# Hybrid gated convolution and linear recurrence block with a SwiGLU feed-forward

A Trainium2 kernel in Tile, and a series of changes to it. Each change is traced through the code, then its result is given.

The kernel normalises 512 tokens of width 1024, runs a gated depthwise convolution branch and a gated linear recurrence branch, mixes them, and applies a feed-forward network with residual adds. The operands of the weight matmuls are split into a rounded `F32R` high part and an `F32R` remainder, and three products are accumulated in PSUM. Most weights pass through `raws` and `hls` as numbered chunks that `weights` by default emits `AHEAD` = 4 chunks early, while `ORDER` interleaves the branches and `run_beside` fills in the convolution. `Sevenfold` and `ffn_seven` compute block products with seven multiplications, using weight sums that vector or GpSimd instructions prepare and mostly store in DRAM tiles. Semaphores are generated from tile accesses, and the `long`, `short`, `wsum` and PSUM tags recycle their slots once the last access of a tile is done.

## The inputs

The reference program's inputs, by name, type and shape:

~~~text
x: float32 [1, 512, 1024]
norm1_g: float32 [1, 1024]
w_in: float32 [1, 1024, 6656]
b_in: float32 [1, 6656]
conv_dw_w: float32 [1, 31, 1024]
conv_dw_b: float32 [1, 1024]
conv_ln_g: float32 [1, 1024]
conv_ln_b: float32 [1, 1024]
conv_w_out: float32 [1, 1024, 1024]
conv_b_out: float32 [1, 1024]
lru_conv_w: float32 [1, 4, 1280]
lru_conv_b: float32 [1, 1280]
lru_wa: float32 [1, 16, 80, 80]
lru_ba: float32 [1, 1280]
lru_wx: float32 [1, 16, 80, 80]
lru_bx: float32 [1, 1280]
lru_lambda: float32 [1, 1280]
lru_w_out: float32 [1, 1280, 1024]
w_mix_out: float32 [1, 1024, 1024]
norm2_g: float32 [1, 1024]
ffn_w1: float32 [1, 1024, 2816]
ffn_w3: float32 [1, 1024, 2816]
ffn_w2: float32 [1, 2816, 1024]
norm_f_g: float32 [1024]
~~~

## The kernel

This version passes the check below.

~~~python
from contextlib import ExitStack
import concourse.bass as bass
import concourse.tile as tile
from concourse import mybir
from concourse.masks import make_identity
from concourse._compat import with_exitstack
F32 = mybir.dt.float32
F32R = mybir.dt.float32r
AF = mybir.ActivationFunctionType
ALU = mybir.AluOpType
P = 128
T = 512
D = 1024
DC = 1024
DR = 1280
DF = 2816
KC = 31
KL = 4
EPS = 1e-6
LRU_C = 8.0
NH, HB = 16, 80
NT = T // P
ND = D // P
NR = DR // P
NF = DF // P
SLOTS, SHORT = 63, 5
RAW = 4
HL = 5
AHEAD = 4
WARM = 12
FEW, MANY = 32, 112
LAG = 12
SEVEN = (2, 3, 4, 5)
SUMS_AT, SUMS_STEP, SUMS_LAG, STORE_LAG = 4, 3, 2, 5
ROWS = [
    ("norm1_g", 8), ("b_in", 52), ("conv_dw_b", 8), ("conv_ln_g", 8), ("conv_ln_b", 8),
    ("conv_b_out", 8), ("lru_conv_b", 10), ("lru_ba", 10), ("lru_bx", 10),
    ("lru_lambda", 10), ("norm2_g", 8), ("lru_conv_w", 40),
    ("conv_dw_w", 248),
]
def gate_pieces():
    out = []
    for j in range(5):
        lo, hi = P * j, P * (j + 1)
        heads = range(lo // HB, (hi - 1) // HB + 1)
        main, runs, blocks, at = [], [], [], 0
        for h in heads:
            c0, c1 = max(lo, HB * h), min(hi, HB * (h + 1))
            main.append((c0 - lo, c1 - c0, c0 - lo, c1 - c0, h, c0 - HB * h, c0 - HB * h))
            for r0, r1 in ((HB * h, c0), (c1, HB * (h + 1))):
                if r1 > r0:
                    assert r0 // P == (r1 - 1) // P
                    runs.append((at, r1 - r0, r0 // P, r0 % P))
                    blocks.append((at, r1 - r0, c0 - lo, c1 - c0, h, r0 - HB * h, c0 - HB * h))
                    at += r1 - r0
        assert at == (112 if j % 2 else FEW)
        out.append((main, runs, blocks))
    return out
@with_exitstack
def tile_block(ctx, tc, a, out):
    nc = tc.nc
    pool = lambda name, bufs, **k: ctx.enter_context(tc.tile_pool(name=name, bufs=bufs, **k))
    consts = pool("consts", 1)
    raws = pool("raws", RAW)
    hls = pool("hls", HL)
    wsums = pool("wsums", 3)
    psum = pool("psum", 6, space=bass.MemoryType.PSUM)
    psum2 = pool("psum2", 2, space=bass.MemoryType.PSUM)
    def tiles(tag, bufs):
        p_ = pool(tag, bufs)
        return lambda name, dtype=F32: p_.tile([P, T], dtype, tag=tag, name=name)
    longt, shortt = tiles("long", SLOTS), tiles("short", SHORT)
    def pairt(name, dtype=F32R):
        return longt(f"{name}h", dtype), longt(f"{name}l", dtype)
    def bank(name):
        return psum.tile([P, T], F32, tag="mm", name=name)
    def bank2(name):
        return psum2.tile([P, T], F32, tag="cv", name=name)
    vec, act, pe, pool_e = nc.vector, nc.scalar, nc.tensor, nc.gpsimd
    newest = {}
    def sub(eng, o, x, y):
        return eng.tensor_tensor(out=o, in0=x, in1=y, op=ALU.subtract)
    def split_to(h, l, full, eng, copy=act.copy):
        copy(h, full)
        last = sub(eng, l, full, h.bitcast(F32))
        if eng is pool_e:
            newest["sub"] = last.ins
        return h, l
    def split(name, full, eng, p_=None, copy=act.copy):
        p_ = p_ or pairt(name)
        return split_to(*p_, full, eng, copy)
    chunks = []
    held = {}
    emitted = [0]
    def wchunk(key, src, kt, cols, where="hl", lo=pool_e, after=None):
        chunks.append((key, src, kt, cols, where, lo, after))
    def emit_chunk():
        key, src, kt, cols, where, lo, after = chunks[emitted[0]]
        emitted[0] += 1
        n = kt * cols
        raw = raws.tile([P, 1024], F32, tag="raw", name=f"raw_{key}")
        rv = raw[:, :n]
        if callable(src):
            src(raw)
        else:
            newest["load"] = nc.sync.dma_start(rv.rearrange("p (k n) -> p k n", k=kt), src).ins
        if where == "hl":
            hl = hls.tile([P, 2, 1024], F32R, tag="hl", name=f"hl_{key}")
            h, l = split_to(hl[:, 0, :n], hl[:, 1, :n], rv, lo)
            if after:
                after(rv, h)
            held[key] = (h.rearrange("p (k n) -> p k n", k=kt), l.rearrange("p (k n) -> p k n", k=kt))
        else:
            held[key] = [
                split_to(longt(f"{key}h{i}", F32R), longt(f"{key}l{i}", F32R), rv[:, i * T : (i + 1) * T], lo)
                for i in range(2)
            ]
    def emit_to(n):
        while emitted[0] < min(len(chunks), n):
            emit_chunk()
    def weights(key, ahead=AHEAD):
        i = next(i for i, c in enumerate(chunks) if c[0] == key)
        emit_to(i + 1 + ahead)
        return held.pop(key)
    w_in = a["w_in"][0].rearrange("(k p) n -> p k n", p=P)
    def w_in_chunk(m):
        wchunk(f"in{m}", w_in[:, :, m * P : (m + 1) * P], ND, P)
    GLU, RX, RG, GA, GB = 0, 16, 26, 36, 44
    pieces = gate_pieces()
    gate_view = lambda v: v.rearrange("p (g e n) -> p g e n", g=2, e=2)
    def gate_chunk(j):
        main, runs, blocks = pieces[j % 5]
        def load(raw):
            pool_e.memset(raw[:, :512], 0.0)
            v = gate_view(raw[:, :512])
            for gi, name in enumerate(("lru_wa", "lru_wx")):
                for ei, blk in ((0, main), (1, blocks)):
                    for r, nr, c, ncol, h, hr, hc in blk:
                        nc.sync.dma_start(v[r : r + nr, gi, ei, c : c + ncol], a[name][0, h + 8 * (j // 5), hr : hr + nr, hc : hc + ncol])
        def below(rv, h):
            if j % 5 % 2 == 0:
                x, y_ = (gate_view(v)[:, :, 1, :] for v in (rv, h))
                vec.tensor_copy(y_[FEW : 2 * FEW], x[:FEW])
                sub(pool_e, y_[2 * FEW : 3 * FEW], x[:FEW], y_[:FEW].bitcast(F32))
        wchunk(f"gate{j}", load, 1, 512, after=below)
    ORDER = """u0 u1 rx0 rx1 gb0 rx2 u2 g0 rx3 gb1 g1 u3 rx4 g2 gb2 r0 r1 u4 g3 rx5 rg0 g4 rx6 rg1 u5 r2 r3 g5 rx7
        gb3 rg2 rx8 g6 rg3 u6 r4 r5 rx9 g7 gb4 rg4 u7 g8 r6 r7 rg5 gb5 g9 rg6 gb6 r8 r9 rg7 gb7 ga0 rg8 ga1 rg9
        ga2 ga3 ga4 ga5 ga6 ga7""".split()
    ORDER = [(t.rstrip("0123456789"), int(t.lstrip("abcdefghijklmnopqrstuvwxyz"))) for t in ORDER]
    for kind, j in ORDER:
        if kind == "g":
            gate_chunk(j)
        elif kind == "u":
            w_in_chunk(GLU + j)
            w_in_chunk(GLU + 8 + j)
        elif kind != "r":
            w_in_chunk({"rx": RX, "rg": RG, "gb": GB, "ga": GA}[kind] + j)
    lru_out = a["lru_w_out"][0].rearrange("(k p) n -> p k n", p=P)
    for j in range(8):
        for hf in range(2):
            wchunk(f"lo{j}_{hf}", lru_out[:, 5 * hf : 5 * hf + 5, j * P : (j + 1) * P], 5, P, lo=vec)
    conv_out = a["conv_w_out"][0].rearrange("(k p) n -> p k n", p=P)
    for j in [0, 4, 1, 5, 2, 6, 3, 7]:
        wchunk(f"co{j}", conv_out[:, :, j * P : (j + 1) * P], ND, P, lo=vec)
    dram = ctx.enter_context(tc.tile_pool(name="dram", bufs=1, space=bass.MemoryType.DRAM))
    class Quartered:
        def __init__(self, name, w, kh, lo, parts=()):
            self.name, self.w, self.kh = name, w, kh
            self.parts = {n: [None] * kh for n in parts}
            self.sums = {(n, k): dram.tile([P, T], F32, tag=f"{name}{n}_{k}", name=f"{name}{n}_{k}") for n in ("t1", "t2", "t3", "t4") if n not in parts for k in range(kh)}
            self.at = {}
            def quarter(n, k):
                if n[0] == "t":
                    return self.sums[n, k][:, :]
                i, h = int(n[1]) - 1, int(n[2]) - 1
                return w[:, k + kh * i, h * T : (h + 1) * T]
            def chunk(key, of):
                def load(raw_t):
                    for i, q in enumerate(of):
                        nc.sync.dma_start(raw_t[:, i * T : (i + 1) * T], quarter(*q))
                for i, q in enumerate(of):
                    self.at[q] = (f"{name}{key}", i)
                wchunk(f"{name}{key}", load, len(of), T, lo=lo)
            for p_ in (("b11", "t1", "b21"), ("t2", "t3", "b22"), ("t4",)):
                p_ = [n for n in p_ if n not in parts]
                for k in range(kh):
                    if len(p_) % 2 and k % 2 == 0:
                        chunk(f"{p_[-1]}_{k}", [(p_[-1], i) for i in (k, k + 1) if i < kh])
                    if len(p_) > 1:
                        chunk(f"{p_[0]}_{k}", [(n, k) for n in p_[:2]])
        def order(self):
            return [j for k in range(self.kh) for j in (k, k + self.kh)]
        def get(self, k, *names, ahead=AHEAD):
            out = []
            for n in names:
                if n in self.parts:
                    out.append(self.parts[n][k])
                    continue
                key, i = self.at[n, k]
                if key not in self.loaded:
                    self.loaded[key] = weights(key, ahead)
                h, l = self.loaded[key]
                out.append((h[:, i, :], l[:, i, :]))
            return out
        loaded = {}
        def make_sums(self, k):
            q = [raws.tile([P, 1024], F32, tag="raw", name=f"{self.name}ws{k}_{i}") for i in range(2)]
            for i, v in enumerate(q):
                nc.sync.dma_start(v, self.w[:, k + self.kh * i, :])
            (q11, q12), (q21, q22) = ((v[:, :T], v[:, T:]) for v in q)
            sub(vec, q22, q22, q12)
            sub(vec, q12, q12, q11)
            vec.tensor_tensor(out=q11, in0=q22, in1=q11, op=ALU.add)
            sub(vec, q21, q21, q11)
            for n, v in (("t1", q12), ("t2", q11), ("t3", q22), ("t4", q21)):
                if n in self.parts:
                    self.parts[n][k] = split(f"{self.name}{n}{k}", v, vec)
                else:
                    nc.sync.dma_start(self.sums[n, k][:, :], v)
    mixq = Quartered("mx", a["w_mix_out"][0].rearrange("(k p) n -> p k n", p=P), ND // 2, vec, ("t1", "t4"))
    w1 = a["ffn_w1"][0].rearrange("(k p) n -> p k n", p=P)
    w3 = a["ffn_w3"][0].rearrange("(k p) n -> p k n", p=P)
    KF = NF // 2
    F_SUMS = ("t2", "t1", "t4", "t3")
    f_sums = {k: dram.tile([P, 4, 1024], F32, tag=f"fs{k}", name=f"fs{k}") for k in SEVEN}
    def f_quarter(n, k, w_, c0, c1):
        c, j = 4 * (int(n[1]) - 1), k + KF * (int(n[2]) - 1)
        return w_[:, c + c0 : c + c1, j * P : (j + 1) * P]
    def f_chunk(n, k):
        def load(raw_t):
            if n[0] == "t":
                nc.sync.dma_start(raw_t, f_sums[k][:, F_SUMS.index(n), :])
            else:
                for i, w_ in enumerate((w1, w3)):
                    nc.sync.dma_start(raw_t[:, i * T : (i + 1) * T].rearrange("p (k n) -> p k n", k=4), f_quarter(n, k, w_, 0, 4))
        wchunk(f"f{n}_{k}", load, 8, P, lo=vec)
    def make_f_sums():
        todo = [(k, i, c) for k in SEVEN for i in range(2) for c in (0, 2)]
        sums_due, stores_due = [], []
        n = 0
        while todo or sums_due or stores_due:
            if stores_due and emitted[0] >= stores_due[0][0]:
                stores_due.pop(0)[1]()
            if sums_due and n >= sums_due[0][0]:
                sums_due.pop(0)[1]()
            if todo and n >= SUMS_AT and (n - SUMS_AT) % SUMS_STEP == 0:
                k, i, c = todo.pop(0)
                raw = wsums.tile([P, 1024], F32, tag="wsum", name=f"fws{k}_{i}_{c}")
                q = [raw[:, 256 * m : 256 * m + 256] for m in range(4)]
                four = (w1, w3)[i].rearrange("p (h k) (e n) -> p h k e n", h=2, e=2)
                with tc.issue_after(newest["load"]):
                    for h in range(2):
                        nc.sync.dma_start(
                            raw[:, h * T : h * T + T].rearrange("p (e k n) -> p e k n", e=2, k=2),
                            four[:, h, c : c + 2, :, k * P : (k + 1) * P].rearrange("p k e n -> p e k n"),
                        )
                def sums(raw=raw, q=q, k=k, at=T * i + P * c):
                    q11, q12, q21, q22 = q
                    with tc.issue_after(newest["sub"]):
                        sub(pool_e, q22, q22, q12)
                        sub(pool_e, q12, q12, q11)
                        pool_e.tensor_tensor(out=q11, in0=q22, in1=q11, op=ALU.add)
                        sub(pool_e, q21, q21, q11)
                    def stores():
                        with tc.issue_after(newest["load"]):
                            nc.sync.dma_start(f_sums[k][:, :, at : at + 256], raw.rearrange("p (m n) -> p m n", m=4))
                    stores_due.append((emitted[0] + STORE_LAG, stores))
                sums_due.append((n + SUMS_LAG, sums))
            n += 1
            yield
    for k in range(KF):
        if k in SEVEN:
            for n in ("b11", "b21", "b22", "t2", "t1", "t3", "t4"):
                f_chunk(n, k)
        else:
            for j in (k, k + KF):
                wchunk(f"f1_{j}", w1[:, :, j * P : (j + 1) * P], ND, P, lo=vec)
                wchunk(f"f3_{j}", w3[:, :, j * P : (j + 1) * P], ND, P, lo=vec)
    outq = Quartered("o", a["ffn_w2"][0].rearrange("(k p) n -> p k n", p=P), NF // 2, vec)
    x2_kept = [[dram.tile([P, T], F32, tag=f"x2k{t}{h}", name=f"x2k{t}{h}") for h in range(2)] for t in range(NT)]
    n_rows = sum(n for _, n in ROWS)
    n_first = ROWS[0][1] + ROWS[1][1]
    par = consts.tile([P, n_rows], F32, name="par")
    row_at = lambda c: (0, c) if c < n_first else (1 + (c - n_first) // P, (c - n_first) % P)
    at, col, parts = 0, {}, []
    for name, n in ROWS:
        col[name] = at
        src = a[name]
        src = src.rearrange("l k (c p) -> (l k c) p", p=P) if len(src.shape) == 3 else src.rearrange("l (c p) -> (l c) p", p=P)
        done = 0
        while done < n:
            m = min(n - done, P - row_at(at + done)[1])
            parts.append((at + done, m, src[done : done + m, :]))
            done += m
        at += n
    rowt = [longt(f"rows{b}") for b in range(row_at(n_rows - 1)[0] + 1)]
    def load_rows(i):
        lo, m, src = parts[i]
        b, r = row_at(lo)
        nc.sync.dma_start(rowt[b][r : r + m, :P], src)
    x_nat = a["x"].rearrange("b (t p) d -> p (b t) d", p=P)
    xt = [[longt(f"x{t}{h}") for h in range(2)] for t in range(NT)]
    def load_x(t):
        for h in range(2):
            nc.sync.dma_start(xt[t][h], x_nat[:, t, h * T : (h + 1) * T])
    eps_t = consts.tile([P, 1], F32, name="eps_t")
    vec.memset(eps_t, EPS)
    warm = consts.tile([P, 1], F32, name="warm")
    act.activation(warm, eps_t, AF.Sqrt)
    ident = consts.tile([P, P], F32, name="ident")
    make_identity(nc, ident)
    ones = consts.tile([P, P], F32, name="ones")
    vec.memset(ones, 1.0)
    onesr = consts.tile([P, P], F32R, name="onesr")
    act.copy(onesr, ones)
    wp = bank2("warm")
    for _ in range(WARM):
        pe.matmul(wp[:, :P], ones, ones, start=True, stop=True)
    first = [i for i, (lo, _, _) in enumerate(parts) if lo < n_first]
    load_x(0)
    load_x(1)
    for i in first:
        load_rows(i)
    def rows_turned(c0, c1):
        pt = bank2(f"par_ps{c0}")
        for c in range(c0, c1, P):
            m = min(P, c1 - c)
            pe.transpose(pt[:, c - c0 : c - c0 + m], rowt[row_at(c)[0]][:m, :P], ident[:m, :m])
        vec.tensor_copy(par[:, c0:c1], pt[:, : c1 - c0])
    def pc(name, i):
        return par[:, col[name] + i : col[name] + i + 1]
    def mm3(ps, ws, xs, lo_last=False):
        n = 3 * len(ws)
        i = 0
        three = [((wh, xh), (wh, xl), (wl, xh)) for (wh, wl), (xh, xl) in zip(ws, xs)]
        if lo_last:
            three = [q[:2] for q in three] + [q[2:] for q in three]
        for l, r in (q for qs in three for q in qs):
            pe.matmul(ps, l, r, start=i == 0, stop=i == n - 1)
            i += 1
    def w_tiles(key, kt, ahead=AHEAD):
        h, l = weights(key, ahead)
        return [(h[:, k, :], l[:, k, :]) for k in range(kt)]
    stats = consts.tile([P, 3 * NT, 3], F32, name="stats")
    n_stats = [0]
    def rstd_begin(half, junk):
        i = n_stats[0]
        n_stats[0] += 1
        ss, r = stats[:, i, :2], stats[:, i, 2:3]
        act.activation(junk, half, AF.Square, accum_out=ss[:, 0:1])
        vec.tensor_scalar(out=ss[:, 0:1], in0=ss[:, 0:1], scalar1=1.0 / D, scalar2=EPS, op0=ALU.mult, op1=ALU.add)
        return ss, r
    def rstd_end(begun, half, junk):
        ss, r = begun
        act.activation(junk, half, AF.Square, accum_out=ss[:, 1:2])
        act.activation(r, ss[:, 1:2], AF.Sqrt, scale=1.0 / D, bias=ss[:, 0:1])
        vec.reciprocal(r, r)
        return r
    def rstd_of(halves, junk, between=None):
        begun = rstd_begin(halves[0], junk[0])
        if between:
            between()
        return rstd_end(begun, halves[1], junk[1])
    def turn_half(name, rows, gname, dest, hf, bk, some=range(ND)):
        cs = slice(hf * 256, hf * 256 + 256)
        for c in some:
            ps = bk[c % len(bk)](f"{name}{hf}{c}")
            for t in range(2):
                src = rows[2 * hf + t][c // 4][:, (c % 4) * P : (c % 4 + 1) * P]
                pe.transpose(ps[:, t * P : (t + 1) * P], src, ident)
            g = pc(gname, c)
            h, l = (v[:, cs] for v in dest[c])
            act.activation(h, ps[:, :256], AF.Copy, scale=g)
            last = vec.scalar_tensor_tensor(out=l, in0=ps[:, :256], scalar=g, in1=h.bitcast(F32), op0=ALU.mult, op1=ALU.subtract)
        return last.ins
    def parts_of(pair_tiles, cs=slice(0, T)):
        return [(h[:, cs], l[:, cs]) for h, l in pair_tiles]
    h1p = [pairt(f"h1{c}") for c in range(ND)]
    def norm1_rows(t):
        junk = [shortt(f"n1j{t}{h}") for h in range(2)]
        r = rstd_of(xt[t], junk)
        for h in range(2):
            vec.tensor_scalar(out=xt[t][h], in0=xt[t][h], scalar1=r, scalar2=None, op0=ALU.mult)
    HALVES = [slice(0, 256), slice(256, 512)]
    EARLY = 2
    EARLY_IN = [(GLU + j + 8 * o) for j in range(EARLY) for o in range(2)]
    early = []
    def early_mm(i, hf):
        m = EARLY_IN[i]
        if hf == 0:
            early.append((m, w_tiles(f"in{m}", ND, 0), bank(f"z{m}")))
        _, ws, ps = early[i]
        mm3(ps[:, HALVES[hf]], ws, parts_of(h1p, HALVES[hf]), lo_last=hf == 0)
    ET = mybir.EngineType
    with tc.manual_schedule(engines={ET.PE, ET.Activation, ET.DVE, ET.SP}):
        norm1_rows(0)
        norm1_rows(1)
        rows_turned(0, n_first)
        emit_to(1)
        turn_half("tx", xt, "norm1_g", h1p, 0, [bank, bank, bank, bank2])
        emit_to(2)
        load_x(2)
        load_x(3)
        norm1_rows(2)
        norm1_rows(3)
        emit_to(3)
        for i in range(len(parts)):
            if i not in first:
                load_rows(i)
        early_mm(0, 0)
        early_mm(1, 0)
        turn_half("tx", xt, "norm1_g", h1p, 1, [bank2, bank, bank])
        emit_to(4)
        early_mm(2, 0)
        early_mm(3, 0)
        rows_turned(n_first, n_rows)
        for i in range(4):
            early_mm(i, 1)
    h1 = parts_of(h1p)
    lam = par[:, col["lru_lambda"] : col["lru_lambda"] + NR]
    sm = consts.tile([P, 6, NR], F32, name="sm")
    ab, e, s, s2, po, c4 = (sm[:, i, :] for i in range(6))
    vec.tensor_scalar(out=e, in0=lam, scalar1=-1.0, scalar2=None, op0=ALU.mult)
    vec.tensor_tensor(out=ab, in0=lam, in1=e, op=ALU.max)
    vec.tensor_scalar(out=c4, in0=e, scalar1=0.0, scalar2=None, op0=ALU.max)
    act.activation(e, ab, AF.Exp, scale=-1.0)
    vec.tensor_scalar(out=s, in0=e, scalar1=2.0, scalar2=None, op0=ALU.add)
    vec.reciprocal(s, s)
    vec.tensor_tensor(out=s, in0=s, in1=e, op=ALU.mult)
    vec.tensor_tensor(out=s2, in0=s, in1=s, op=ALU.mult)
    n_terms = 9
    vec.tensor_scalar(out=po, in0=s2, scalar1=1.0 / (2 * n_terms - 1), scalar2=1.0 / (2 * n_terms - 3), op0=ALU.mult, op1=ALU.add)
    for k in range(n_terms - 3, -1, -1):
        vec.tensor_tensor(out=po, in0=po, in1=s2, op=ALU.mult)
        vec.tensor_scalar(out=po, in0=po, scalar1=1.0 / (2 * k + 1), scalar2=None, op0=ALU.add)
    vec.tensor_tensor(out=po, in0=po, in1=s, op=ALU.mult)
    vec.scalar_tensor_tensor(out=c4, in0=po, scalar=2.0, in1=c4, op0=ALU.mult, op1=ALU.add)
    c8 = consts.tile([P, NR], F32, name="c8")
    vec.tensor_scalar(out=c8, in0=c4, scalar1=-LRU_C / 2, scalar2=None, op0=ALU.mult)
    vec.tensor_scalar(out=c4, in0=c4, scalar1=-LRU_C / 4, scalar2=None, op0=ALU.mult)
    bh = consts.tile([P, 2, NR], F32, name="bh")
    for g, name in enumerate(("lru_ba", "lru_bx")):
        vec.tensor_scalar(out=bh[:, g, :], in0=par[:, col[name] : col[name] + NR], scalar1=0.5, scalar2=None, op0=ALU.mult)
    def b_in(m):
        return pc("b_in", m)
    ready = {m: ps for m, _, ps in early}
    def in_mm(m):
        if m in ready:
            return ready.pop(m)
        ws = w_tiles(f"in{m}", ND)
        ps = bank(f"z{m}")
        mm3(ps, ws, h1)
        return ps
    u = []
    un = []
    def dw(c, s):
        return pc("conv_dw_w", (KC - 1 - s) * 8 + c)
    def beside():
        tot = None
        for c0 in range(0, 8, 2):
            while len(u) < c0 + 2:
                yield
            cs = (c0, c0 + 1)
            acc = {}
            for c in cs:
                acc[c] = bank2(f"cv{c}")
                act.activation(acc[c], u[c], AF.Identity, scale=dw(c, 0), bias=pc("conv_dw_b", c))
            for s in range(1, KC):
                for c in cs:
                    vec.scalar_tensor_tensor(out=acc[c][:, s:], in0=u[c][:, : T - s], scalar=dw(c, s), in1=acc[c][:, s:], op0=ALU.mult, op1=ALU.add)
                    yield
            for c in cs:
                act.copy(u[c], acc[c])
                yield
        uc = u
        def column_mean(name, tot, scale):
            ps = bank2(f"{name}p")
            for i, v in enumerate(tot):
                pe.matmul(ps, onesr, v, start=i == 0, stop=i == 1)
            act.activation(ps, ps, AF.Copy, scale=scale)
            return ps
        def pause(n):
            for _ in range(n):
                yield
        tot = longt("lnmt")
        vec.tensor_tensor(out=tot, in0=uc[0], in1=uc[1], op=ALU.add)
        for c in range(2, 8):
            yield
            vec.tensor_tensor(out=tot, in0=tot, in1=uc[c], op=ALU.add)
        tot = split("lnms", tot, vec)
        yield from pause(LAG)
        mean = column_mean("lnm", tot, 1.0 / DC)
        yield
        tot = longt("lnvt")
        for c in range(8):
            sub(vec, uc[c], uc[c], mean)
            q = tot if c == 0 else shortt(f"sq{c}")
            act.activation(q, uc[c], AF.Square)
            yield
            if c:
                vec.tensor_tensor(out=tot, in0=tot, in1=q, op=ALU.add)
                yield
        tot = split("lnvs", tot, vec)
        yield from pause(LAG)
        rs = column_mean("lnv", tot, 1.0 / DC)
        act.activation(rs, rs, AF.Sqrt, bias=eps_t)
        vec.reciprocal(rs, rs)
        yield from pause(5)
        for c in range(8):
            vec.tensor_tensor(out=uc[c], in0=uc[c], in1=rs, op=ALU.mult)
            yield
            act.activation(uc[c], uc[c], AF.Silu, scale=pc("conv_ln_g", c), bias=pc("conv_ln_b", c))
            un.append(split(f"un{c}", uc[c], vec))
            yield
    side = beside()
    def run_beside(n):
        for _ in range(n):
            next(side, None)
    def glu(j):
        pv = in_mm(GLU + j)
        run_beside(6 if j > 1 else 0)
        pg = in_mm(GLU + 8 + j)
        sg = shortt(f"sg{j}")
        act.activation(sg, pg, AF.Sigmoid, bias=b_in(GLU + 8 + j))
        uj = longt(f"u{j}")
        vec.scalar_tensor_tensor(out=uj, in0=pv, scalar=b_in(GLU + j), in1=sg, op0=ALU.add, op1=ALU.mult)
        u.append(uj)
        run_beside(6 if j else 0)
    xb, xbp = [], []
    def rx(j):
        ps = in_mm(RX + j)
        act.activation(ps, ps, AF.Identity, bias=b_in(RX + j))
        o = longt(f"xb{j}")
        lw = lambda s: pc("lru_conv_w", (KL - 1 - s) * NR + j)
        act.activation(o, ps, AF.Identity, scale=lw(0), bias=pc("lru_conv_b", j))
        for s in range(1, KL):
            vec.scalar_tensor_tensor(out=o[:, s:], in0=ps[:, : T - s], scalar=lw(s), in1=o[:, s:], op0=ALU.mult, op1=ALU.add)
        xb.append(o)
        p_ = pairt(f"xb{j}")
        split(f"xb{j}", o, vec, p_)
        xbp.append(p_)
        ext_in(j)
    ext = {}
    def ext_in(i):
        g5, i5 = i - i % 5, i % 5
        for j5 in range(5):
            for at_, nr, tl, r0 in pieces[j5][1]:
                if tl != i5:
                    continue
                key = g5 + j5
                if key not in ext:
                    ext[key] = pairt(f"ext{key}") if j5 % 2 else (longt(f"ext{key}", F32R),)
                src = [v[r0 : r0 + nr, :].bitcast(F32) for v in xbp[i]]
                places = [(0, at_, 0), (1, at_, 1)] if j5 % 2 else [(0, at_ + FEW * k, k % 2) for k in range(3)]
                for d, at0, k in places:
                    nc.sync.dma_start(ext[key][d][at0 : at0 + nr, :].bitcast(F32), src[k])
    hs = xb
    def gates(j):
        hv, lv = (gate_view(v[:, 0, :]) for v in weights(f"gate{j}"))
        j5 = j % 5
        banks = []
        for g in range(2):
            ps = bank(f"g{j}_{g}")
            (wh, oh), (wl, ol) = ((v[:, g, 0, :], v[:, g, 1, :]) for v in (hv, lv))
            xh, xl = xbp[j]
            mms = [(wh, xh), (wh, xl), (wl, xh)]
            if j5 % 2:
                eh, el = ext[j]
                mms += [(l[:MANY], r[:MANY]) for l, r in ((oh, eh), (oh, el), (ol, eh))]
            else:
                mms.append((oh[: 3 * FEW], ext[j][0][: 3 * FEW]))
            for k, (l, r) in enumerate(mms):
                pe.matmul(ps, l, r, start=k == 0, stop=k == len(mms) - 1)
            banks.append(ps)
        r_, i_ = banks
        th = longt(f"th{j}")
        act.activation(th, r_, AF.Tanh, scale=0.5, bias=bh[:, 0, j : j + 1])
        act.activation(i_, i_, AF.Tanh, scale=0.5, bias=bh[:, 1, j : j + 1])
        A = longt(f"ea{j}")
        act.activation(A, th, AF.Exp, scale=c8[:, j : j + 1], bias=c8[:, j : j + 1])
        act.activation(r_, th, AF.Tanh, scale=c4[:, j : j + 1], bias=c4[:, j : j + 1])
        vec.scalar_tensor_tensor(out=r_, in0=A, scalar=1.0, in1=r_, op0=ALU.add, op1=ALU.mult)
        vec.scalar_tensor_tensor(out=xb[j], in0=i_, scalar=1.0, in1=xb[j], op0=ALU.add, op1=ALU.mult)
        vec.tensor_scalar(out=A, in0=r_, scalar1=1.0, scalar2=None, op0=ALU.add)
        vec.scalar_tensor_tensor(out=th, in0=A, scalar=1.0, in1=r_, op0=ALU.add, op1=ALU.mult)
        rec[j] = A, th
    rec = {}
    def recur(j):
        A, m2 = rec.pop(j)
        mu = bank(f"mu{j}")
        act.activation(mu, m2, AF.Sqrt, scale=-0.25)
        vec.tensor_tensor(out=mu, in0=xb[j], in1=mu, op=ALU.mult)
        vec.tensor_tensor_scan(xb[j], A, mu, 0.0, op0=ALU.mult, op1=ALU.add)
    sgb, sga = [None] * 8, [None] * 8
    def sig(base, j, dest, name):
        ps = in_mm(base + j)
        dest[j] = longt(f"{name}{j}")
        act.activation(dest[j], ps, AF.Sigmoid, bias=b_in(base + j))
    y = []
    def rg(j):
        ps = in_mm(RG + j)
        act.activation(ps, ps, AF.Gelu_apprx_tanh, bias=b_in(RG + j))
        vec.tensor_tensor(out=ps, in0=hs[j], in1=ps, op=ALU.mult)
        y.append(split(f"y{j}", ps, vec))
    f_sums_steps = make_f_sums()
    for kind, j in ORDER:
        next(f_sums_steps, None)
        if kind == "u":
            glu(j)
        elif kind == "rx":
            rx(j)
            run_beside(4)
        elif kind == "g":
            gates(j)
        elif kind == "r":
            recur(j)
        elif kind == "rg":
            rg(j)
            run_beside(6)
        elif kind == "gb":
            sig(GB, j, sgb, "sgb")
            run_beside(6)
        else:
            sig(GA, j, sga, "sga")
            run_beside(8)
    for j in range(8):
        ws = w_tiles(f"lo{j}_0", 5) + w_tiles(f"lo{j}_1", 5)
        ps = bank(f"yb{j}")
        mm3(ps, ws, y)
        vec.tensor_tensor(out=sgb[j], in0=ps, in1=sgb[j], op=ALU.mult)
        run_beside(8)
        next(f_sums_steps, None)
        if j in (2, 4, 6):
            mixq.make_sums(j // 2 - 1)
    yb = sgb
    run_beside(1000)
    for _ in f_sums_steps:
        pass
    add = lambda o, x, y: vec.tensor_tensor(out=o, in0=x, in1=y, op=ALU.add)
    LO, HI = HALVES
    class Sevenfold:
        def __init__(self, q):
            self.q, self.uv, self.ops = q, [], []
            self.name, self.kh = q.name, q.kh
        def tile(self, j, make):
            k, i = j % self.kh, j // self.kh
            if i == 0:
                self.uv.append((longt(f"{self.name}u{k}"), longt(f"{self.name}v{k}")))
            for dst, cs in zip(self.uv[k], HALVES):
                make(cs, dst[:, HALVES[i]])
            if i:
                self.pair(k, *self.uv[k])
        def pair(self, k, ua, va):
            n = self.name
            u_ = split(f"{n}us{k}", ua, vec)
            s1 = shortt(f"{n}s1{k}")[:, LO]
            add(s1, va[:, LO], va[:, HI])
            sp = longt(f"{n}s1p{k}", F32R)
            split_to(sp[:, LO], sp[:, HI], s1, vec)
            e = longt(f"{n}e{k}")
            sub(vec, e[:, HI], ua[:, LO], va[:, LO])
            sub(vec, va[:, LO], s1, ua[:, LO])
            sub(vec, e[:, LO], ua[:, HI], va[:, LO])
            self.ops.append((u_, sp, e, va))
        def product(self, banks, i, x_, w_, start, stop, again=False):
            (xh, xl), (wh, wl) = x_, w_
            ts = slice(i * P, (i + 1) * P)
            for n, (l_, r_) in enumerate(((xh, wh), (xh, wl), (xl, wh))):
                pe.matmul(banks[i], l_[:, ts], r_, start=start and n == 0, stop=stop and n == 2, skip_group_check=again)
        def run(self, sums, begun, end):
            n, kh, get = self.name, self.kh, self.q.get
            quarter = lambda p_, cs: tuple(v[:, cs] for v in p_)
            plus = lambda t, h, b_: add(sums[t][h], b_, sums[t][h])
            late = []
            r1, r2, r5 = ([bank(f"{n}{r}{i}") for i in range(2)] for r in ("r1", "r2", "r5"))
            for k in range(kh):
                wb21, wb11, wt1 = get(k, "b21", "b11", "t1")
                u_, sp, e, va = self.ops[k]
                todo = [(r1, quarter(u_, LO), wb11), (r2, quarter(u_, HI), wb21), (r5, (sp[:, LO], sp[:, HI]), wt1)]
                ends = k == kh - 1
                order = [(r, i) for i in range(2) for r in (0, 1)] + [(2, 0), (2, 1)] if ends else [(r, i) for r in range(3) for i in range(2)]
                for r, i in order:
                    self.product(todo[r][0], i, *todo[r][1:], k == 0, ends)
                    if ends and r == 1:
                        plus(i, 0, r1[i])
                        plus(i, 0, r2[i])
                late.append((split(f"{n}eb{k}", e, vec), split(f"{n}vb{k}", va, vec)))
                if k == 0:
                    begun()
            r2, r7 = [bank(f"{n}r3{i}") for i in range(2)], [bank2(f"{n}r7{i}") for i in range(2)]
            def second(k, wb22, wt2, wt3):
                e, va = late[k]
                todo = [(r7, quarter(e, HI), wt3), (r1, quarter(va, LO), wt2), (r2, quarter(e, LO), wb22)]
                ends = k == kh - 1
                order = [(r, i) for i in range(2) for r in (1, 2)] + [(0, 0), (0, 1)] if ends else [(r, i) for r in range(3) for i in range(2)]
                for r, i in order:
                    self.product(todo[r][0], i, *todo[r][1:], r != 1 and k == 0, ends, r == 1)
            def third(i, ks):
                for k in ks:
                    self.product(r1, i, quarter(late[k][1], HI), *get(k, "t4"), False, k == kh - 1, True)
            for k in range(kh - 1):
                second(k, *get(k, "b22", "t2", "t3"))
                if k == 0:
                    for i in range(2):
                        plus(i, 1, r5[i])
                        plus(2 + i, 1, r5[i])
            act.activation(warm, late[-1][1][0][:, :1].bitcast(F32), AF.Sqrt, scale=0.0, bias=eps_t)
            last = get(kh - 1, "b22", "t2", "t3", ahead=AHEAD - 1)
            end(lambda: second(kh - 1, *last), plus, r1, r2, r7, third)
    m7 = Sevenfold(mixq)
    for n, j in enumerate(mixq.order()):
        ws = w_tiles(f"co{j}", ND)
        ps = bank(f"ya{j}")
        mm3(ps, ws, un)
        o = sga[j]
        vec.scalar_tensor_tensor(out=o, in0=ps, scalar=pc("conv_b_out", j), in1=o, op0=ALU.add, op1=ALU.mult)
        m7.tile(j, lambda cs, dst: add(dst, o[:, cs], yb[j][:, cs]))
        if n == 0:
            mixq.make_sums(3)
    x2 = [[longt(f"x2{t}{h}") for h in range(2)] for t in range(NT)]
    for t in range(NT):
        for h in range(2):
            nc.sync.dma_start(x2[t][h], x_nat[:, t, h * T : (h + 1) * T])
    h2p = [pairt(f"h2{c}") for c in range(ND)]
    xs = []
    def mix_end(second, plus, r1, r2, r7, third):
        sc = [[longt(f"xs{t}{h}") for h in range(2)] for t in range(NT)]
        xs.extend(sc)
        begun = [rstd_begin(x2[t][0], sc[t][0]) for t in range(2)]
        def scaled(t, h):
            r = rstd_end(begun[t], x2[t][h], sc[t][h])
            for i in range(2):
                vec.tensor_scalar(out=sc[t][i], in0=x2[t][i], scalar1=r, scalar2=None, op0=ALU.mult)
                nc.sync.dma_start(x2_kept[t][i][:, :], x2[t][i])
        with tc.manual_schedule(engines={ET.PE, ET.Activation, ET.DVE}):
            second()
            plus(0, 1, r1[0])
            plus(0, 1, r2[0])
            plus(2, 1, r1[0])
            plus(1, 1, r1[1])
            plus(1, 1, r2[1])
            plus(3, 1, r1[1])
            for t in range(2):
                scaled(t, 1)
            for i in range(2):
                third(i, range(2))
            for q in range(2):
                turn_half("th", xs, "norm2_g", h2p, 0, [bank], range(4 * q, 4 * q + 4))
                for i in range(2):
                    third(i, [2 + q])
            for i in range(2):
                plus(2 + i, 1, r7[i])
                plus(2 + i, 0, r7[i])
            begun.extend(rstd_begin(x2[t][1], sc[t][1]) for t in (2, 3))
            emit_to(emitted[0] + 1)
            for i in range(2):
                plus(2 + i, 0, r1[i])
            for t in (2, 3):
                scaled(t, 0)
    m7.run(x2, lambda: None, mix_end)
    o7 = Sevenfold(outq)
    sums_of = iter(range(KF))
    def out_sums(n):
        with tc.issue_after(turned):
            for _ in range(n):
                k = next(sums_of, None)
                if k is not None:
                    outq.make_sums(k)
    def ffn_out(j, p1, p3):
        s_ = shortt(f"si{j}")
        act.activation(s_, p1, AF.Silu)
        o7.tile(j, lambda cs, dst: vec.tensor_tensor(out=dst, in0=s_[:, cs], in1=p3[:, cs], op=ALU.mult))
    first_two = [0, KF]
    wf = [(w_tiles(f"f1_{j}", ND, 0), w_tiles(f"f3_{j}", ND, 0)) for j in first_two]
    pf = [(bank(f"f1_{j}"), bank(f"f3_{j}")) for j in first_two]
    for hf in range(2):
        if hf:
            turned = turn_half("th", xs, "norm2_g", h2p, 1, [bank2])
        for i in range(EARLY):
            for w_, p_ in zip(wf[i], pf[i]):
                mm3(p_[:, HALVES[hf]], w_, parts_of(h2p, HALVES[hf]))
    h2 = parts_of(h2p)
    with tc.issue_after(turned):
        emit_to(emitted[0] + 3)
    for i, j in enumerate(first_two):
        ffn_out(j, *pf[i])
    f_in = {n: [] for n in ("a11", "a12", "a22", "s1", "s2", "s3", "s4")}
    def f_inputs():
        for k in range(4):
            a1, a2 = [longt(f"hf{c}") for c in (k, k + 4)]
            for v, c in ((a1, k), (a2, k + 4)):
                pool_e.tensor_tensor(out=v, in0=h2p[c][0].bitcast(F32), in1=h2p[c][1].bitcast(F32), op=ALU.add)
            g = [longt(f"hs{k}_{i}") for i in range(2)]
            s1, s2, s3, s4 = (v[:, cs] for v in g for cs in HALVES)
            add(s1, a1[:, HI], a2[:, HI])
            sub(vec, s2, s1, a1[:, LO])
            sub(vec, s3, a1[:, LO], a1[:, HI])
            sub(vec, s4, a2[:, LO], s2)
            s12, s34 = [split(f"hs{k}_{i}", v, vec) for i, v in enumerate(g)]
            for n, p_, cs in (
                ("a11", h2p[k], LO), ("a12", h2p[k + 4], LO), ("a22", h2p[k + 4], HI),
                ("s1", s12, LO), ("s2", s12, HI), ("s3", s34, LO), ("s4", s34, HI),
            ):
                f_in[n].append(tuple(v[:, cs] for v in p_))
    with tc.issue_after(turned):
        f_inputs()
    def ffn_seven(k):
        u_, v_ = longt(f"ou{k}"), longt(f"ov{k}")
        def product(ps, x_, w_, again=False):
            h, l = weights(f"f{w_}_{k}")
            for i in range(2):
                for c, (xh, xl) in enumerate(f_in[x_]):
                    for m, (lw, rx_) in enumerate(((h, xh), (h, xl), (l, xh))):
                        pe.matmul(
                            ps[:, HALVES[i]], lw[:, 4 * i + c, :], rx_, start=not (again or i or c or m),
                            stop=bool(i and c == 3 and m == 2), skip_group_check=True,
                        )
        def out_of(c, dst):
            act.activation(c[:, LO], c[:, LO], AF.Silu)
            vec.tensor_tensor(out=dst, in0=c[:, LO], in1=c[:, HI], op=ALU.mult)
        r1, r2, r3, r5, r7 = bank(f"fr1_{k}"), bank2(f"fr2_{k}"), bank(f"fr3_{k}"), bank2(f"fr5_{k}"), bank(f"fr7_{k}")
        product(r1, "a11", "b11")
        c11 = shortt(f"c11_{k}")
        act.copy(c11, r1)
        product(r2, "a12", "b21")
        add(c11, r2, c11)
        out_of(c11, u_[:, LO])
        product(r3, "s4", "b22")
        product(r1, "s2", "t2", True)
        q = shortt(f"q_{k}")
        act.copy(q, r1)
        product(r5, "s1", "t1")
        add(q, r5, q)
        c12 = shortt(f"c12_{k}")
        add(c12, r3, q)
        out_of(c12, u_[:, HI])
        product(r7, "s3", "t3")
        c21 = shortt(f"c21_{k}")
        act.copy(c21, r7)
        add(q, r7, q)
        out_of(q, v_[:, HI])
        product(r1, "a22", "t4", True)
        add(c21, r1, c21)
        out_of(c21, v_[:, LO])
        o7.uv.append((u_, v_))
        o7.pair(k, u_, v_)
    for k in range(1, KF):
        if k in SEVEN:
            ffn_seven(k)
            out_sums(k % 2)
            continue
        for j in (k, k + KF):
            p1, p3 = bank(f"f1_{j}"), bank(f"f3_{j}")
            mm3(p1, w_tiles(f"f1_{j}", ND), h2)
            mm3(p3, w_tiles(f"f3_{j}", ND), h2)
            ffn_out(j, p1, p3)
        out_sums(2 if k < KF - 1 else KF)
    x2 = [[longt(f"x2b{t}{h}") for h in range(2)] for t in range(NT)]
    gf = pairt("gf", F32)
    o_nat = out.rearrange("b (t p) d -> p (b t) d", p=P)
    def loads():
        for t in range(NT):
            for h in range(2):
                nc.sync.dma_start(x2[t][h], x2_kept[t][h][:, :])
        for h in range(2):
            nc.sync.dma_start(gf[h], a["norm_f_g"][h * T : (h + 1) * T].partition_broadcast(P))
    def finish(t, rest=None):
        h = 1 if rest else 0
        o = [shortt(f"of{t}{i}") for i in range(2)]
        def scaled(i):
            vec.tensor_tensor(out=o[i], in0=x2[t][i], in1=gf[i], op=ALU.mult)
        def between():
            scaled(h)
            if rest:
                rest()
            scaled(1 - h)
        r = rstd_of([x2[t][h], x2[t][1 - h]], [bank(f"jk{t}{i}") for i in range(2)], between)
        vec.tensor_scalar(out=o[1 - h], in0=o[1 - h], scalar1=r, scalar2=None, op0=ALU.mult)
        if t == 2:
            vec.tensor_scalar(out=o[h], in0=o[h], scalar1=r, scalar2=None, op0=ALU.mult)
        else:
            act.activation(o[h], o[h], AF.Copy, scale=r)
        for i in (1 - h, h):
            nc.sync.dma_start(o_nat[:, t, i * T : (i + 1) * T], o[i])
    def out_end(second, plus, r1, r2, r7, third):
        kh, hold = outq.kh, 3
        second()
        for i in range(2):
            plus(i, 1, r1[i])
            plus(i, 1, r2[i])
            plus(2 + i, 1, r1[i])
        for i in range(2):
            finish(i)
        for i in range(2):
            for h in (1, 0):
                plus(2 + i, h, r7[i])
        for k in range(kh - hold):
            for i in range(2):
                third(i, [k])
        for k in range(kh - hold, kh):
            outq.get(k, "t4")
        for i in range(2):
            def rest():
                third(i, range(kh - hold, kh))
                plus(2 + i, 0, r1[i])
            finish(2 + i, rest)
    o7.run(x2, loads, out_end)
_INS = [
    "x", "norm1_g", "w_in", "b_in", "conv_dw_w", "conv_dw_b", "conv_ln_g", "conv_ln_b",
    "conv_w_out", "conv_b_out", "lru_conv_w", "lru_conv_b", "lru_wa", "lru_ba", "lru_wx",
    "lru_bx", "lru_lambda", "lru_w_out", "w_mix_out", "norm2_g", "ffn_w1", "ffn_w3", "ffn_w2",
    "norm_f_g",
]
_OUTS = [((1, T, D), "float32")]
def kernel(**inputs):
    import numpy as _np
    import concourse.bacc as _bacc
    import concourse.tile as _tile
    from concourse import mybir as _mybir
    from concourse.bass_utils import run_bass_kernel_spmd as _run
    nc = _bacc.Bacc("TRN2", target_bir_lowering=False, num_devices=1)
    arrays, args = {}, {}
    for name in _INS:
        arr = _np.ascontiguousarray(inputs[name])
        arrays[f"in_{name}_dram"] = arr
        args[name] = nc.dram_tensor(f"in_{name}_dram", arr.shape, _mybir.dt.from_np(arr.dtype), kind="ExternalInput").ap()
    outs = [
        nc.dram_tensor(f"out_{i}_dram", shape, _mybir.dt.from_np(_np.dtype(dtype)), kind="ExternalOutput").ap()
        for i, (shape, dtype) in enumerate(_OUTS)
    ]
    with _tile.TileContext(nc) as tc:
        tile_block(tc, args, outs[0])
    r = _run(nc, [arrays], core_ids=[0])
    return r.results[0]["out_0_dram"]
~~~

## The check

Each version is built for the chip and then run in the instruction-level simulator with its race detector on. The run must end, and the outputs must be finite and agree with the reference within bounds. A version can fail by a data race (a PSUM bank conflict among them), a semaphore race, a deadlock, NaN or inf, wrong values, a read of memory that it has not written, or a refusal by the build. The simulator fills memory that was never written with NaN and refuses most reads of bytes that still belong to an earlier tile. Tile gives a tile its slot at its first write; tiles of one tag take their slots in the order in which the code first writes them, while other ready work may be reordered; a deadlock over slots is found when the kernel is built.

## Change 1, to the kernel above

~~~diff
--- before.py
+++ after.py
@@ -23,7 +23,7 @@
 ND = D // P
 NR = DR // P
 NF = DF // P
-SLOTS, SHORT = 63, 5
+SLOTS, SHORT = 69, 5
 RAW = 4
 HL = 5
 AHEAD = 4
~~~

The change raises `SLOTS`, the buffer count of the `long` pool, from 63 to 69 and leaves every other pool as it was. Two things are to be checked: whether `long`, `short`, `raws`, `hls`, `wsums` and `consts` together fit in the usable SBUF of a partition, and whether every first write of a `long` tile obtains a slot whose earlier tile has been fully read.

A `long` tile is `[P, T]` in a 4-byte type, 512 × 4 = 2 KiB per partition, so 69 slots need 138 KiB where 63 need 126. The pools opened before it are `raws` with 4 × 4 = 16 KiB, `hls` with 5 × 8 = 40 KiB, `wsums` with 3 × 4 = 12 KiB, and `consts`. In `consts`, `par` has 428 columns (1712 bytes), `ident`, `ones` and `onesr` take 1536, and the small tiles 512: 3760 bytes, or 3.67 KiB.

The page "SBUF — State Buffer" of the Trainium skill leaves about 208 KiB of a partition usable, after 16 KiB of descriptor scratch is taken from 224. Subtracting 68 + 3.67 leaves at most about 136.3 KiB, less than 138. With 63 slots and the 10 KiB of `short`, the tiles add up to 207.67 KiB, and the kernel above, which passes, shows that they fit.

A first write that finds a free slot among 63 also finds one among 69, so slot reuse raises no obstacle. It is never reached: the `long` pool itself cannot be placed, even before `short` is counted.

Verdict: the build refuses it.

Result: the version was refused by the build.

~~~text
ValueError: Not enough space for pool "long" with 138 kb per partition, max_allocated=0 in MemoryType.SB. There was 136.03125 kb per partition left
  Pool allocated at kernel.py:62
  line 932, in kernel: tile_block(tc, args, outs[0])
~~~

## Change 2, to the kernel above

~~~diff
--- before.py
+++ after.py
@@ -30,7 +30,8 @@
 WARM = 12
 FEW, MANY = 32, 112
 LAG = 12
-SEVEN = (2, 3, 4, 5)
+PIECES = 3
+SEVEN = (2, 3, 4, 5, 6, 7)
 SUMS_AT, SUMS_STEP, SUMS_LAG, STORE_LAG = 4, 3, 2, 5
 ROWS = [
     ("norm1_g", 8), ("b_in", 52), ("conv_dw_b", 8), ("conv_ln_g", 8), ("conv_ln_b", 8),
@@ -63,7 +64,7 @@
     consts = pool("consts", 1)
     raws = pool("raws", RAW)
     hls = pool("hls", HL)
-    wsums = pool("wsums", 3)
+    wsums = pool("wsums", PIECES)
     psum = pool("psum", 6, space=bass.MemoryType.PSUM)
     psum2 = pool("psum2", 2, space=bass.MemoryType.PSUM)
     def tiles(tag, bufs):
@@ -239,7 +240,7 @@
         sums_due, stores_due = [], []
         n = 0
         while todo or sums_due or stores_due:
-            if stores_due and emitted[0] >= stores_due[0][0]:
+            if stores_due and (emitted[0] >= stores_due[0][0] or not (todo or sums_due)):
                 stores_due.pop(0)[1]()
             if sums_due and n >= sums_due[0][0]:
                 sums_due.pop(0)[1]()
@@ -634,13 +635,11 @@
             mixq.make_sums(j // 2 - 1)
     yb = sgb
     run_beside(1000)
-    for _ in f_sums_steps:
-        pass
     add = lambda o, x, y: vec.tensor_tensor(out=o, in0=x, in1=y, op=ALU.add)
     LO, HI = HALVES
     class Sevenfold:
         def __init__(self, q):
-            self.q, self.uv, self.ops = q, [], []
+            self.q, self.uv, self.ops, self.waiting = q, [], [], []
             self.name, self.kh = q.name, q.kh
         def tile(self, j, make):
             k, i = j % self.kh, j // self.kh
@@ -649,10 +648,18 @@
             for dst, cs in zip(self.uv[k], HALVES):
                 make(cs, dst[:, HALVES[i]])
             if i:
-                self.pair(k, *self.uv[k])
+                self.waiting.append((k, *self.uv[k]))
+                self.release()
+        def release(self, keep=0):
+            while len(self.waiting) > keep:
+                self.pair(*self.waiting.pop(0))
         def pair(self, k, ua, va):
             n = self.name
-            u_ = split(f"{n}us{k}", ua, vec)
+            p_ = None
+            if n == "o" and k < PIECES:
+                both = wsums.tile([P, 1024], F32R, tag="wsum", name=f"{n}us{k}")
+                p_ = both[:, :T], both[:, T:]
+            u_ = split(f"{n}us{k}", ua, vec, p_)
             s1 = shortt(f"{n}s1{k}")[:, LO]
             add(s1, va[:, LO], va[:, HI])
             sp = longt(f"{n}s1p{k}", F32R)
@@ -717,6 +724,9 @@
         m7.tile(j, lambda cs, dst: add(dst, o[:, cs], yb[j][:, cs]))
         if n == 0:
             mixq.make_sums(3)
+        next(f_sums_steps, None)
+    for _ in f_sums_steps:
+        pass
     x2 = [[longt(f"x2{t}{h}") for h in range(2)] for t in range(NT)]
     for t in range(NT):
         for h in range(2):
@@ -834,6 +844,7 @@
         c12 = shortt(f"c12_{k}")
         add(c12, r3, q)
         out_of(c12, u_[:, HI])
+        o7.release(1 if k == SEVEN[-1] and len(SEVEN) > 5 else 0)
         product(r7, "s3", "t3")
         c21 = shortt(f"c21_{k}")
         act.copy(c21, r7)
@@ -843,12 +854,13 @@
         add(c21, r1, c21)
         out_of(c21, v_[:, LO])
         o7.uv.append((u_, v_))
-        o7.pair(k, u_, v_)
+        o7.waiting.append((k, u_, v_))
     for k in range(1, KF):
         if k in SEVEN:
             ffn_seven(k)
             out_sums(k % 2)
             continue
+        o7.release()
         for j in (k, k + KF):
             p1, p3 = bank(f"f1_{j}"), bank(f"f3_{j}")
             mm3(p1, w_tiles(f"f1_{j}", ND), h2)
~~~

The change extends `SEVEN` to six values, steps `make_f_sums` through the `co` loop, queues `pair` calls behind `release`, and places the split `u_` of early `o7` pairs in `wsum` tiles. Two things are to be checked: whether every `wsum` slot is free of `f_sums` work when `u_` takes it, and whether the order set by `release` lets 63 `long` slots serve every first write.

`make_f_sums` has 6 × 2 × 2 = 24 loads, at `n` = 4 + 3i, and its last sum at `n` = 75. Bodies 0–63 run in `ORDER`, 64–71 in the `lo` loop, 72–77 in the `co` loop. Each store precedes the load three tiles on; the closest, tiles 12 and 14, are popped at bodies 49 and 55, just ahead of loads 15 and 17. Then `not (todo or sums_due)` lets bodies 76 and 77 pop the last two stores. The three `both` tiles follow, match the three slots, and end the tag.

A finished `o7` pair keeps `sp`, `e` and `va` in `long`, plus two tiles of `u_` from `k` = 3. With 16 `h2p` tiles and 16 `hs` splits, `ffn_seven(7)` holds 24 + 4 + 32 = 60, since `release(1)` leaves pair 6 queued. The `hs` splits are done by `k` = 8, and `k` = 10 reaches 44 + 2 + 16 = 62. `run` starts at 49; `loads` adds 10, and the splits of `k` = 2 peak at 63. Earlier code therefore frees a slot for every first write.

Verdict: it passes the check.

Result: the version passed the check.

## Change 3, on top of change 2

~~~diff
--- before.py
+++ after.py
@@ -23,7 +23,7 @@
 ND = D // P
 NR = DR // P
 NF = DF // P
-SLOTS, SHORT = 63, 5
+SLOTS, SHORT = 69, 5
 RAW = 4
 HL = 5
 AHEAD = 4
~~~

The change raises `SLOTS` from 63 to 69 in the version that keeps `u_` of early `o7` pairs in `wsum` tiles, with the other pools unchanged. Two things are to be checked: whether first writes of `long` tiles around `release` and `Sevenfold.run` each obtain a slot no longer in use, and whether all SBUF pools, `consts` included, fit in the usable bytes of a partition.

Each `o7` pair leaves `sp`, `e` and `va` in `long`, with two more tiles for `u_` from `k` = 3 on, so `run` starts with 3 × 3 + 8 × 5 = 49. `loads` adds eight `x2b` and two `gf` tiles, and the `eb` and `vb` splits bring the peak of 63 at `k` = 2. Around `release`, `ffn_seven(7)` holds 24 + 4 tiles of `o7`, 16 of `h2p` and 16 `hs` splits, 60 in all. Sixty-nine slots cover every first write there.

A slot is 512 × 4 = 2 KiB per partition, so the pool grows from 126 to 138 KiB. Opened before it are `raws` with 16 KiB, `hls` with 40, `wsums` with `PIECES` × 4 = 12, and `consts`, whose tiles add up to 3760 bytes, or 3.67 KiB. The page "SBUF — State Buffer" of the Trainium skill puts the usable part of a partition at about 208 KiB. That leaves 208 − 71.67, at most about 136.3 KiB, which is short of 138 even before the 10 KiB of `short`. The `long` pool cannot be placed, and the build stops there.

Verdict: the build refuses it.

Result: the version was refused by the build.

~~~text
ValueError: Not enough space for pool "long" with 138 kb per partition, max_allocated=0 in MemoryType.SB. There was 136.03125 kb per partition left
  Pool allocated at kernel.py:63
  line 944, in kernel: tile_block(tc, args, outs[0])
~~~
